# A change to a kernel

A Trainium2 kernel in raw Bass. Each change is traced through the code before it is run; then its result is given, and at the end why.

## The inputs

From the reference program:

~~~python
D_MODEL = 1024
BATCH = 1
SEQ = 512
DEPTH = 1
DEC_BATCH = 1
DEC_SEQ = 256
PAST_LEN = 128
SSM_EXPAND = 2
D_INNER = SSM_EXPAND * D_MODEL
SSM_HEAD_DIM = 64
SSM_HEADS = D_INNER // SSM_HEAD_DIM
SSM_GROUPS = 8
HEADS_PER_GROUP = SSM_HEADS // SSM_GROUPS
D_STATE = 128
CONV_K = 5
CHUNK = 128
CONV_CH = D_INNER + 2 * SSM_GROUPS * D_STATE
DT_MIN = 1e-3
DT_MAX = 1e-1
POOL_WIDTH = D_MODEL
POOL_WINDOWS = (2, 4, 8, 16)
POOL_GROUPS = len(POOL_WINDOWS)
POOL_GROUP_DIM = POOL_WIDTH // POOL_GROUPS
N_EXPERTS = 16
CAPACITY_FACTOR = 2
EXPERT_FF = 2816
EPS = 1e-6
IN_COLS = D_INNER + CONV_CH + 2 * SSM_HEADS + POOL_WIDTH + 2 * D_MODEL
kernel_name = "hybrid_ssd_pool_ec_encoder"
~~~

The reference program's inputs, by name, type and shape:

~~~text
x_prompt: float32 [1, 512, 1024]
x_sample: float32 [1, 256, 1024]
norm_mix_w: float32 [1, 1024]
w_in: float32 [1, 1024, 9280]
conv_w: float32 [1, 5, 4096]
conv_b: float32 [1, 4096]
dt_bias_f: float32 [1, 32]
dt_bias_b: float32 [1, 32]
a_log_f: float32 [1, 32]
a_log_b: float32 [1, 32]
d_skip: float32 [1, 32]
ssm_norm_w: float32 [1, 2048]
w_ssm_out: float32 [1, 2048, 1024]
w_pool: float32 [1, 4, 256, 256]
pool_scale: float32 [1, 1024]
w_o: float32 [1, 1024, 1024]
norm_ffn_w: float32 [1, 1024]
w_router: float32 [1, 1024, 16]
w_gate: float32 [1, 16, 1024, 2816]
w_up: float32 [1, 16, 1024, 2816]
w_down: float32 [1, 16, 2816, 1024]
norm_final_w: float32 [1024]
~~~

## The kernel

This version passes the check below. Parts that the changes do not touch are left out, as marked.

~~~python
from contextlib import ExitStack
import concourse.bass as bass
from concourse import mybir
F32 = mybir.dt.float32
F32R = mybir.dt.float32r
I32 = mybir.dt.int32
U32 = mybir.dt.uint32
ALU = mybir.AluOpType
ACT = mybir.ActivationFunctionType
AX_X = mybir.AxisListType.X
P = 128
D = 1024
KD = D // P
SEQS = (512, 256)
T = sum(SEQS)
NT = T // P
NTP = SEQS[0] // P
G = 8
H = 4
HD = 64
GW = H * HD
NH = 2 * G * H
TAPS = 5
CONV_IN = 2 + SEQS[0] + 4 + SEQS[1] + 2
CONV_OUT = CONV_IN - (TAPS - 1)
# ... lines 26 to 35 left out
E = 16
# ... lines 37 to 39 left out
FT = 2816 // P
# ... lines 41 to 48 left out
LOG_TERMS = 9
DEC = 3
STATE_STEPS = ((0, 3), (1, 2), (2, 1), (4, 5))
STATE_FROM = (None, 0, 1, None)
# ... lines 53 to 62 left out
class Steps:
    def __init__(self, eng, sem, base=0):
        self.eng, self.sem, self.base, self.n = eng, sem, base, 0
    def __call__(self, ins):
        ins.then_inc(self.sem, 1)
        self.n += 1
        self.eng.wait_ge(self.sem, self.base + self.n)
class Alloc:
# ... lines 71 to 78 left out
    def sems(self, *names):
        return [self.sem(n) for n in names]
# ... lines 81 to 86 left out
def mixer(nc, block, signals, A, cst, acs, ys, us, gx, h2, xa, prob, idx, held, e_raw, s_eraw):
    with ExitStack() as ctx:
        a = Alloc(nc, ctx, signals)
        ident, tri_f, tri_b, ones, neg_half = cst
        h_hi, h_lo, edge, pscale, nw, fo, raw, wx_hi, wx_lo = held
        with ExitStack() as scan:
# ... lines 93 to 96 left out
            conv_tab = b.sb("conv_tab", [P, G, 4 * (TAPS + 1)])
            skip_tab = b.sb("skip_tab", [P, G, H])
            with ExitStack() as first:
# ... lines 100 to 104 left out
                wdt = e.sb("wdt", [P, KD, NH])
                nmix = e.sb("nmix", [P, KD])
                ssq_x = e.sb("ssq_x", [P, NT])
                rstd_x = e.sb("rstd_x", [P, NT])
                bias = e.sb("bias", [P, NH])
                alog = e.sb("alog", [P, NH])
                ea = e.sb("ea", [P, NH])
                v, r, ex, z, q, p, dt, dA, acum, tot = (e.sb(f"h_{n}", [P, NT, NH])
                                                        for n in ("v", "r", "e", "z", "q", "p", "dt", "dA", "acum", "tot"))
                dAd = e.sb("dAd", [P, 2, NT, G * H])
# ... lines 115 to 177 left out
        pdg = pdg_bank[:, 0:GW]
        p_bc = off_banks[:, 0:T]
        p_dt, p_f, p_b, p_tot = (t[:, 0:NT * NH].rearrange("p (c n) -> p c n", c=NT)
# ... lines 181 to 192 left out
        m_par, s_ysp, s_wh, s_wl = a.sems("m_par", "s_ysp", "s_wh", "s_wl")
        s_raw = a.sems("s_raw0", "s_raw1")
        m_up = a.sems("m_up0", "m_up1")
        s_yld = a.sems(*[f"s_yld{g}" for g in range(G - 1)])
        s_gt = a.sems("s_gt0", "s_gt1")
        s_yh, s_yl, s_yl7, s_ga, s_gb, s_mg, s_mh, s_ml = a.sems(
            "s_yh", "s_yl", "s_yl7", "s_ga", "s_gb", "s_mg", "s_mh", "s_ml")
        s_bc = a.sems(*[f"s_bc{i}" for i in range(DEC)])
        s_zero, s_go, s_cpar, s_fe, s_head = a.sems("s_zero", "s_go", "s_cpar", "s_fe", "s_head")
        m_fo = a.sems("m_fo0", "m_fo1")
        s_upz, s_win, s_edge, s_pool, s_ph, s_pl = a.sems(
            "s_upz", "s_win", "s_edge", "s_pool", "s_ph", "s_pl")
        s_proj, s_pad, s_tap0, s_tap, s_conv, s_tanh, s_u = a.sems("s_proj", "s_pad", "s_tap0", "s_tap", "s_conv", "s_tanh", "s_u")
        s_zt, s_zs = a.sems("s_zt", "s_zs")
        s_tr, s_xb, s_cbm, s_ct, s_xw = a.sems("s_tr", "s_xb", "s_cbm", "s_ct", "s_xw")
        s_ust, s_stm, s_st = a.sems("s_ust", "s_stm", "s_st")
        s_rel, s_seg, s_exp, s_wf, s_wb, s_m, s_y = a.sems("s_rel", "s_seg", "s_exp", "s_wf", "s_wb", "s_m", "s_y")
        s_ycs, s_yc, s_yz = a.sems("s_ycs", "s_yc", "s_yz")
        s_sq, s_rs, s_yn, s_yt, s_yte = a.sems("s_sq", "s_rs", "s_yn", "s_yt", "s_yte")
        s_wo = [None, None, *a.sems(*[f"r_wo{k}" for k in range(2, KD)])]
        s_x, s_xa, s_h2 = (a.sems(f"{n}0", f"{n}1") for n in ("r_x", "r_xa", "r_h2"))
        m_c, m_n, m_pr, m_pr2, s_woh, s_wol, s_wrn, s_init = a.sems(
            "r_c", "r_n", "r_pr", "r_pr2", "r_woh", "r_wol", "r_wrn", "r_init")
        s_o, s_x2, s_sq2, s_rs2, s_h, s_t, s_ht, s_l, s_mx, s_nb, s_e, s_den, s_pr = a.sems(
            "r_o", "r_x2", "r_sq", "r_rs", "r_h", "r_t", "r_ht", "r_l", "r_mx", "r_nb", "r_e", "r_den", "r_prob")
        s_pb, s_pt, s_cp, s_ch, s_picks, s_ia, s_idx = a.sems("c_pb", "c_pt", "c_cp", "c_ch", "c_picks", "c_ia", "c_idx")
        m_x = a.sems(*[f"m_x{c}" for c in range(NT)])
        m_small, m_const, m_acs, m_ident, m_nmix, s_wdn, s_rb = a.sems(
            "m_small", "m_const", "m_acs", "m_ident", "m_nmix", "s_wdn", "s_rb")
        m_xT = a.sems(*[f"m_xT{k}" for k in range(KD)])
# ... lines 223 to 229 stand in the diff
        shares = (*((0, *part) for part in parts), *((k, 0, T) for k in range(1, KD)))
        def by_group(t):
            return t.rearrange("p c (g x) -> p g c x", g=G)
        def by_dir(t, d):
            return t.rearrange("p c (g d h) -> p c g d h", g=G, d=2)[:, :, :, d, :]
        def is0(g):
            return g == 0
        def weight(g, m):
            if m < 2:
                return m if g == 0 else 8 * g - 2 + m
            return 8 * g + m if g == 0 else 8 * g + m - 2
# ... lines 241 to 295 left out
        def _(sp):
# ... lines 297 to 304 left out
            load_xT(2)
            sp.dma_start(ident[:], A["ident"]).then_inc(m_ident, 16)
            for c in range(NT - 1):
# ... lines 308 to 314 stand in the diff
                sp.dma_start(raw[:, n % 2, 0:width(n)], src).then_inc(s_raw[n % 2], 16)
            def load_fill(k):
                q, i = (POOL_ORDER[k // 2], k % 2) if k < 8 else ((k - 8) // 4, (2, 4, 3, 5)[(k - 8) % 4])
# ... lines 318 to 323 stand in the diff
            sp.dma_start(bias[:], A["dt_bias"].partition_broadcast(P)).then_inc(m_const, 16)
            sp.dma_start(alog[:], A["a_log"].partition_broadcast(P)).then_inc(m_const, 16)
            sp.dma_start(tri_f[:], A["tri_f"]).then_inc(m_const, 16)
            sp.dma_start(tri_b[:], A["tri_b"]).then_inc(m_const, 16)
            sp.dma_start(skip_tab[:], A["d_skip"]).then_inc(m_par, 16)
            sp.dma_start(edge[:].rearrange("p q n -> p (q n)"), A["edge"].partition_broadcast(P)).then_inc(m_par, 16)
            for m in range(4, 6):
                load(weight(0, m), A["w_x"][0, m])
            for g in range(1, G):
                load(weight(g, 0), A["w_x"][g, 0])
                load(weight(g, 1), A["w_x"][g, 1])
                for m in range(2, 6):
                    load(weight(g, m), A["w_x"][g, m])
# ... lines 337 to 378 left out
        def _(pool):
            def load_bc(gs, c):
                if not (is0(gs) and c < DEC):
                    pool.wait_ge(s_y, 6 * gs + (c - DEC + 1))
                elif c == 0:
# ... lines 384 to 387 left out
            def ssd(gs):
# ... lines 389 to 391 left out
                pool.sem_inc(s_go, 1)
                for lo, hi in ((0, NTP), (NTP, NT)):
                    col = chunk_col(lo)
                    ins = pool.tensor_copy(ct[:, lo:hi, :].rearrange("p c n -> p (c n)"),
                                           u[:, 3, col:col + (hi - lo) * P])
                ins.then_inc(s_ct, 1)
# ... lines 398 to 400 left out
                for c in range(NT):
# ... lines 402 to 410 left out
                    pool.tensor_tensor(mat[:, c], cbm[:, c, 0, :].unsqueeze(1).to_broadcast([P, H, P]),
                                       head_tab[:, gs, DT, c, 0:H].unsqueeze(2).to_broadcast([P, H, P]), ALU.mult)\
# ... lines 413 to 419 left out
            def group_rstd(gs):
                pool.wait_ge(s_sq, 6 * gs + NT)
                pool.sem_inc(s_go, 1)
                rs = Steps(pool, s_rs, 2 * gs)
                rs(pool.tensor_scalar(ssq[:], ssq[:], 1.0 / GW, EPS, ALU.mult, ALU.add))
# ... lines 425 to 435 left out
                for lo, hi, at in ((0, SEQS[0], POOL_AT[0]), (SEQS[0], T, POOL_AT[1])):
                    pool.dma_start(up[n % 2][:, :, at:at + hi - lo],
                                   us[2 * q:2 * q + 2, :, lo:hi].rearrange("i p t -> p i t")).then_inc(m_up[n % 2], 16)
# ... lines 439 to 454 stand in the diff
                ssd(gs)
                rest(gs)
            pool.wait_ge(s_u, 4 * G)
# ... lines 458 to 460 left out
            pool.sem_inc(s_go, 1)
# ... lines 462 to 473 left out
            pool.sem_inc(s_go, 1)
# ... lines 475 to 486 left out
            pool.sem_inc(s_go, 1)
# ... lines 488 to 490 left out
            pool.sem_inc(s_go, 1)
            pool.tensor_tensor(wr[:], wr[:], nffn_c[:].unsqueeze(2).to_broadcast([P, KD, E]), ALU.mult).then_inc(s_wrn, 1)
            pool.wait_ge(s_proj, summed(2 * KD - 1))
            pool.sem_inc(s_go, 1)
# ... lines 495 to 497 left out
            for t in range(NT):
                pool.wait_ge(s_sq2, t + 1)
                rs = Steps(pool, s_rs2, 2 * t)
                rs(pool.tensor_scalar(ssq_r[:, t:t + 1], ssq_r[:, t:t + 1], 1.0 / D, EPS, ALU.mult, ALU.add))
                rs(pool.tensor_tensor(rstd_r[:, t:t + 1], ssq_r[:, t:t + 1], neg_half[:, 0:1], ALU.pow))
        @block.scalar
        def _(act):
            def high(n):
                act.wait_ge(s_raw[n % 2], 16 * (n // 2 + 1))
                if before(n):
                    act.wait_ge(s_proj, before(n))
                act.activation(unit(n, 0), raw[:, n % 2, 0:width(n)], ACT.Copy).then_inc(s_wh, 1)
# ... lines 510 to 530 left out
            def pool_out(q, i):
# ... lines 532 to 534 left out
                act.activation(out_buf[out_slot(n)], pp[n % 2][:, 0:T], ACT.Copy,
                               scale=pscale[:, 2 * q + i:2 * q + i + 1]).then_inc(s_fe, 1)
# ... lines 537 to 549 left out
            def first_tap(g, j):
# ... lines 551 to 555 left out
                act.activation(u[:, j, :], pad[:, j % 2, 0:CONV_OUT], ACT.Identity,
                               scale=conv_tab[:, g, w0:w0 + 1], bias=conv_tab[:, g, w0 + TAPS:w0 + TAPS + 1])\
                   .then_inc(s_tap0, 1)
            def tanh_conv(g, j):
                act.wait_ge(s_conv, 4 * g + (j + 1))
                if not (is0(g) and j < 2):
                    act.wait_ge(s_u, 4 * g + (j - 1))
                act.activation(th[:, j % 2, :], u[:, j, :], ACT.Tanh).then_inc(s_tanh, 1)
# ... lines 564 to 578 left out
            def span(gs, c):
                act.wait_ge(s_bc[c % DEC], 16 * NT // DEC * gs + 16 * (c // DEC + 1))
                act.wait_ge(s_head, 1)
                for h in range(H):
                    ins = act.activation(dec[:, c % DEC, 0, h, :], dec[:, c % DEC, 0, h, :], ACT.Relu,
                                         scale=-1.0, bias=head_tab[:, gs, ACUM, c, h:h + 1])
                ins.then_inc(s_rel, 1)
            def decay(gs, c):
                act.wait_ge(s_seg, 6 * gs + (c + 1))
                act.activation(dec[:, c % DEC, 0], dec[:, c % DEC, 0], ACT.Exp, scale=-1.0).then_inc(s_exp, 1)
# ... lines 589 to 604 left out
            def y_high(g):
# ... lines 606 to 608 left out
                for i in range(2):
                    act.activation(y_hi[g][:, i, :], y_lo[g][:, i, :].bitcast(F32), ACT.Copy,
                                   scale=nw[:, 2 * g + i:2 * g + i + 1]).then_inc(s_yh, 1)
            def y_high_turned(c):
                g = G - 1
                act.wait_ge(s_yt, 6 * g + (c + 1))
                for i in range(2):
                    ins = act.activation(y_hi[g][:, i, c * P:(c + 1) * P], pyt7[c % 2][:, i * P:(i + 1) * P], ACT.Copy,
                                         scale=nw[:, 2 * g + i:2 * g + i + 1])
                ins.then_inc(s_yte, 1)
# ... lines 619 to 804 left out
            def softmax_exp(t):
                act.wait_ge(s_nb, 1 if t < NTP else 2)
                act.activation(prob[:, t, :], p_l[:, t * E:(t + 1) * E], ACT.Exp, bias=mxl[:, t:t + 1],
                               scale=rstd_r[:, t:t + 1], accum_out=den[:, t:t + 1]).then_inc(s_e, 1)
            def sums_out(lo, hi):
                for d, sign in enumerate((1.0, -1.0)):
                    rows_d = slice(d * G * H, (d + 1) * G * H)
                    ins = act.activation(acT[rows_d, lo:hi].rearrange("r c l -> r (c l)"), p_T[rows_d, 0:(hi - lo) * P],
                                         ACT.Copy, scale=sign)
                ins.then_inc(s_copy, 1)
            act.dma_start(nmix[:], A["norm_mix"]).then_inc(m_nmix, 16)
            def first_high(k):
                act.wait_ge(m_xT[k], 16)
                act.activation(h_hi[:, k, :], hT[:, k, :], ACT.Copy, scale=nmix[:, k:k + 1]).then_inc(s_hh, 1)
# ... lines 819 to 821 left out
            act.wait_ge(m_nmix, 16)
            first_high(0)
            high(weight(0, 0))
            high(weight(0, 1))
# ... lines 826 to 834 left out
                act.activation(rb[:, lo:hi], p_bc[:, lo:hi], ACT.Copy).then_inc(s_rb, 1)
            for i, (k, lo, hi) in enumerate(shares):
                act.wait_ge(s_hT, i + 1)
# ... lines 838 to 846 stand in the diff
            high(weight(0, 5))
            to_pad(0, 2)
            first_tap(0, 2)
# ... lines 850 to 861 stand in the diff
            sums_out(NTP, NT)
            act.wait_ge(s_copy, 2)
# ... lines 864 to 876 stand in the diff
                both(g, g - 1, g - 2 if g > 1 else None)
            last(G - 1, G - 2)
            for t in range(NTP):
# ... lines 880 to 892 left out
        def _(pe):
            def channels(g, j, part):
                if part == 0:
                    if j >= 2:
                        pe.wait_ge(s_pad, 4 * g + (j - 1))
                    elif not is0(g):
                        pe.wait_ge(s_zs, 2 * g + (j - 1))
                    pe.wait_ge(s_wl, weight(g, j) + 1)
                rows(j, weight(g, j), part)
# ... lines 902 to 909 left out
            def fill(k, part):
                if part == 0:
                    if k < EARLY:
                        pe.wait_ge(s_pad, 4 * (k // 2 + 1) + 3 + k % 2)
                    elif k < EARLY + 2:
# ... lines 915 to 932 left out
            def gate_rows(g, c):
                j, part = (4, c) if c < NTP else (5, c - NTP)
                if part == 0:
# ... lines 936 to 939 left out
                    pe.wait_ge(s_wl, weight(g, 5) + 1)
# ... lines 941 to 991 left out
            def turn_y(gy, c):
# ... lines 993 to 997 left out
                elif c == 0 if gy == G - 1 else gy + c:
# ... lines 999 to 1003 left out
            def both(g, gs, gy):
                f = 2 * (g - 1)
                for c in range(NT):
# ... lines 1007 to 1012 stand in the diff
                states(gs, 0)
                channels(g, 2, 1)
                states(gs, 1)
                channels(g, 2, 2)
                states(gs, 2)
                channels(g, 3, 0)
                states(gs, 3)
                channels(g, 3, 1)
                output(gs, 0)
                channels(g, 3, 2)
# ... lines 1023 to 1096 left out
            def keep_warm(n, to):
                for _ in range(n):
# ... lines 1099 to 1171 left out
            def pair(j0, lo, hi, k, waits):
                for j in (j0, j0 + 1):
# ... lines 1174 to 1177 left out
                        if lo <= n0 and n1 <= hi:
                            for i, (w, h) in enumerate(three(wx_hi, wx_lo, h_hi, h_lo)):
                                mm = pe.matmul(pp[j % 2][:, n0:n1], w[:, j % 2, k * P:(k + 1) * P], h[:, k, n0:n1],
                                               start=(k == 0 and i == 0), stop=(k == KD - 1 and i == 2))
# ... lines 1182 to 1188 stand in the diff
                pair(0, 0, T, k, lambda j: ((s_wl, weight(0, j) + 1),))
            pe.wait_ge(m_ident, 16)
            pe.wait_ge(s_rstd, 2)
            for lo, hi in parts:
                for c in range(lo // P, hi // P):
                    mm = pe.matmul(p_bc[:, c * P:(c + 1) * P], rstd_x[:, c:c + 1].to_broadcast([P, P]), ident[:],
                                   start=True, stop=True)
                mm.then_inc(s_rows, 1)
            pe.wait_ge(s_wdn, 1)
            for c in range(NT):
                for k in range(KD):
                    mm = pe.matmul(p_dt[:, c, :], hT[:, k, c * P:(c + 1) * P], wdt[:, k, :],
                                   start=(k == 0), stop=(k == KD - 1))
            mm.then_inc(s_dt, 1)
            for i, (k, lo, hi) in enumerate(shares):
                pe.wait_ge(s_hl, KD + i + 1)
                pair(2, lo, hi, k, lambda j: ((s_pad, j - 1), (s_wl, weight(0, j) + 1)))
            for c in range(NT):
# ... lines 1207 to 1215 stand in the diff
                    mm = pe.matmul(p_T[d * G * H:(d + 1) * G * H, c * P:(c + 1) * P], dAd[:, d, c, :], w[:],
                                   start=True, stop=True)
            mm.then_inc(s_cumT, 1)
            channels(1, 0, 0)
            pe.wait_ge(s_copy, 1)
            for c in range(NTP, NT):
                for d, w in enumerate((tri_f, tri_b)):
                    mm = pe.matmul(p_T[d * G * H:(d + 1) * G * H, (c - NTP) * P:(c - NTP + 1) * P], dAd[:, d, c, :],
# ... lines 1224 to 1231 stand in the diff
            residual()
        @block.vector
        def _(dve):
            def low(n):
                dve.wait_ge(s_wh, n + 1)
                dve.tensor_tensor(unit(n, 1), raw[:, n % 2, 0:width(n)], unit(n, 0).bitcast(F32), ALU.subtract)\
                   .then_inc(s_wl, 1)
            sums = Steps(dve, s_win)
            def pool_sum(n, s):
# ... lines 1241 to 1250 left out
                sums(dve.tensor_tensor(dst[:, :, 0:length], src[:, :, 0:length], src[:, :, shift:shift + length],
                                       ALU.add))
            def pool_in(n):
# ... lines 1254 to 1258 left out
                for at, length in zip(POOL_AT, SEQS):
                    left = src[:, :, at - half:at]
                    ins = dve.tensor_tensor(left, left, edge[:, q, 0:half].unsqueeze(1).to_broadcast([P, 2, half]),
                                            ALU.mult)
                    if half > 1:
                        right = src[:, :, at + length - 2 * half + 1:at + length - half]
                        ins = dve.tensor_tensor(right, right,
                                                edge[:, q, half:w - 1].unsqueeze(1).to_broadcast([P, 2, half - 1]),
                                                ALU.mult)
                ins.then_inc(s_edge, 1)
                dve.wait_ge(s_edge, n + 1)
                for at, lo, length in zip(POOL_AT, (0, SEQS[0]), SEQS):
                    ins = dve.scalar_tensor_tensor(out=pooled[1 - q % 2][:, :, lo:lo + length],
                                                   in0=src[:, :, at - half:at - half + length], scalar=1.0 / w,
                                                   in1=src_in[:, :, at:at + length], op0=ALU.mult, op1=ALU.subtract)
                ins.then_inc(s_pool, 1)
# ... lines 1275 to 1278 left out
            def conv(g, j, k0=1, k1=TAPS):
                w0 = j * (TAPS + 1)
                for k in range(k0, k1):
                    if k == 1:
                        dve.wait_ge(s_tap0, 4 * g + (j + 1))
                    else:
                        dve.wait_ge(s_tap, (TAPS - 2) * (4 * g + j) + k - 1)
                    ins = dve.scalar_tensor_tensor(out=u[:, j, :], in0=pad[:, j % 2, k:k + CONV_OUT],
                                                   scalar=conv_tab[:, g, w0 + k:w0 + k + 1], in1=u[:, j, :],
                                                   op0=ALU.mult, op1=ALU.add)
                    ins.then_inc(s_tap if k < TAPS - 1 else s_conv, 1)
            def silu(g, j):
                dve.wait_ge(s_tanh, 4 * g + (j + 1))
                dve.wait_ge(s_conv, 4 * g + (j + 1))
                dve.scalar_tensor_tensor(out=u[:, j, :], in0=th[:, j % 2, :], scalar=1.0, in1=u[:, j, :],
                                         op0=ALU.add, op1=ALU.mult).then_inc(s_u, 1)
            def gate(g, j):
                lo, hi = (0, NTP) if j == 4 else (NTP, NT)
                dve.wait_ge(s_zt, 2 * g + (j - 3))
                flat = zs[:, lo:hi, :].rearrange("p c w -> p (c w)")
                dve.scalar_tensor_tensor(out=flat, in0=flat, scalar=1.0, in1=pp[j % 2][:, 0:(hi - lo) * GW],
                                         op0=ALU.add, op1=ALU.mult).then_inc(s_zs, 1)
            def y_low(g):
                for i in range(2):
                    dve.wait_ge(s_yh, 2 * g + i + 1)
                    dve.scalar_tensor_tensor(out=y_lo[g][:, i, :], in0=y_lo[g][:, i, :].bitcast(F32),
                                             scalar=nw[:, 2 * g + i:2 * g + i + 1], in1=y_hi[g][:, i, :].bitcast(F32),
                                             op0=ALU.mult, op1=ALU.subtract).then_inc(s_yl, 1)
            def y_low_turned(c):
                g = G - 1
                dve.wait_ge(s_yte, 6 * g + (c + 1))
                for i in range(2):
                    ins = dve.scalar_tensor_tensor(out=y_lo[g][:, i, c * P:(c + 1) * P], in0=pyt7[c % 2][:, i * P:(i + 1) * P],
                                                   scalar=nw[:, 2 * g + i:2 * g + i + 1],
                                                   in1=y_hi[g][:, i, c * P:(c + 1) * P].bitcast(F32),
                                                   op0=ALU.mult, op1=ALU.subtract)
                ins.then_inc(s_yl7, 1)
# ... lines 1316 to 1318 left out
            def merged_in(i):
                t_a, t_b, mx = (gt[:, i % 2, x, :] for x in range(3))
                dve.wait_ge(s_gt[i % 2], 16 * (i // 2 + 1))
                dve.scalar_tensor_tensor(out=t_b, in0=t_b, scalar=1.0, in1=mx, op0=ALU.add, op1=ALU.mult)\
                   .then_inc(s_gb, 1)
                dve.wait_ge(s_proj, summed(2 * i + 1))
                dve.scalar_tensor_tensor(out=t_a, in0=t_a, scalar=1.0, in1=pp[i % 2][:, 0:T],
                                         op0=ALU.add, op1=ALU.mult).then_inc(s_ga, 1)
            def merged_out(i):
# ... lines 1328 to 1330 left out
                dve.tensor_tensor(t_a, t_a, t_b, ALU.add).then_inc(s_mg, 1)
# ... lines 1332 to 1337 left out
            def masked_cb(gs, c):
# ... lines 1339 to 1341 left out
                dve.tensor_tensor(cbm[:, c, 0, :], pcb[c % 2], tri_f[:], ALU.mult)
                dve.tensor_tensor(cbm[:, c, 1, :], pcb[c % 2], tri_b[:], ALU.mult).then_inc(s_cbm, 1)
            def weighted(gs, c):
                dve.wait_ge(s_wf, 6 * gs + (c + 1))
                for h in range(H):
                    ins = dve.scalar_tensor_tensor(out=mat[:, c, h, :], in0=cbm[:, c, 1, :],
                                                   scalar=head_tab[:, gs, DT, c, H + h:H + h + 1], in1=mat[:, c, h, :],
                                                   op0=ALU.mult, op1=ALU.add)
                ins.then_inc(s_wb, 1)
            def spans(gs, c):
                dve.wait_ge(s_rel, 6 * gs + (c + 1))
                for h in range(H):
                    ins = dve.scalar_tensor_tensor(out=dec[:, c % DEC, 0, h, :], in0=dec[:, c % DEC, 1, h, :],
                                                   scalar=head_tab[:, gs, ACUM, c, H + h:H + h + 1],
                                                   in1=dec[:, c % DEC, 0, h, :], op0=ALU.add, op1=ALU.max)
                ins.then_inc(s_seg, 1)
# ... lines 1358 to 1361 left out
            def carry(gs, k):
# ... lines 1363 to 1369 left out
                for d, c in enumerate(STATE_STEPS[k]):
                    ins = dve.tensor_tensor(heads(stt[:, d, :]), heads(st[:, STATE_FROM[k], d, :]),
                                            per_head(head_tab[:, gs, DC, c, d * H:(d + 1) * H]), ALU.mult)
                ins.then_inc(s_stm, 1)
                dve.wait_ge(s_stm, 2 * gs + k)
                dve.tensor_tensor(st[:, k], stt[:], pstate[k % 2], ALU.add).then_inc(s_st, 1)
            N_YCS = sum(2 + (c in FWD_STATE) + (c in BWD_STATE) - 1 for c in range(NT))
            def combine(gs, c, ycs):
# ... lines 1378 to 1380 left out
                for d in dirs:
                    ins = dve.tensor_tensor(heads(off[:, d, :]), heads(poff[:, d, :]),
                                            per_head(head_tab[:, gs, DS, c, d * H:(d + 1) * H]), ALU.mult)
                ins.then_inc(s_ycs, 1)
# ... lines 1385 to 1388 left out
                dve.tensor_tensor(y[:, c, :], y[:, c, :], off[:, dirs[-1], :], ALU.add).then_inc(s_yc, 1)
# ... lines 1390 to 1393 left out
            def normed(gs):
                dve.wait_ge(s_rs, 2 * gs + 2)
                dve.wait_ge(s_yz, 6 * gs + NT)
                for c in range(NT):
                    ins = dve.tensor_scalar(y[:, c, :], y[:, c, :], rstd[:, c:c + 1], None, ALU.mult)
                ins.then_inc(s_yn, 1)
# ... lines 1400 to 1557 left out
            def add(t):
# ... lines 1559 to 1565 left out
                dve.tensor_tensor(x2[:, t % 2, :], p_o[t % 2][:], xin[:, t % 2, :], ALU.add).then_inc(s_x2, 1)
# ... lines 1567 to 1575 left out
            def softmax(part, between=None):
# ... lines 1577 to 1586 left out
                dve.reciprocal(den[:, lo:hi], den[:, lo:hi]).then_inc(s_den, 1)
                dve.wait_ge(s_den, part + 1)
                if part:
                    dve.tensor_tensor(pblk[:, :, 32:ROWS], prob[:, lo:hi, :],
                                      den[:, lo:hi].unsqueeze(2).to_broadcast([P, hi - lo, E]), ALU.mult).then_inc(s_pb, 1)
                dve.tensor_tensor(prob[:, lo:hi, :], prob[:, lo:hi, :],
                                  den[:, lo:hi].unsqueeze(2).to_broadcast([P, hi - lo, E]), ALU.mult).then_inc(s_pr, 1)
            ch = Steps(dve, s_ch)
            def chosen(part):
                return ((slice(0, E), SEQS[0], CAPS[0]), (slice(32, ROWS), SEQS[1], CAPS[1]))[part]
            def values(part):
                r, n, _ = chosen(part)
# ... lines 1599 to 1602 left out
            def top(part, i):
                r, n, _ = chosen(part)
                ch(dve.max(tops[r, 8 * i:8 * i + 8], (left if i else pt)[r, 0:n]))
            def found(part, i):
                r, n, _ = chosen(part)
                ch(dve.max_index(place[r, 8 * i:8 * i + 8], tops[r, 8 * i:8 * i + 8], (left if i else pt)[r, 0:n]))
            def dropped(part, i):
                r, n, _ = chosen(part)
# ... lines 1611 to 1616 left out
            def numbered(part):
                r, _, cap = chosen(part)
                dve.tensor_scalar(picks[r, 0:cap], place[r, 0:cap], float(part * SEQS[0]), None, ALU.add).then_inc(s_picks, 1)
            def residual():
                add(0)
                add(1)
                norm(0)
                norm(1)
                add(2)
                norm(2)
                add(3)
# ... lines 1628 to 1631 left out
                add(4)
# ... lines 1633 to 1637 left out
                add(5)
# ... lines 1639 to 1651 left out
            def first_low(k):
                dve.wait_ge(s_hh, k + 1)
                dve.scalar_tensor_tensor(out=h_lo[:, k, :], in0=hT[:, k, :], scalar=nmix[:, k:k + 1],
                                         in1=h_hi[:, k, :].bitcast(F32), op0=ALU.mult, op1=ALU.subtract).then_inc(s_hl, 1)
            def scaled_to_pad(j):
                dve.wait_ge(s_proj, projected(0, j))
                dve.wait_ge(s_zero, 1)
                dve.wait_ge(s_rb, 2)
# ... lines 1660 to 1665 stand in the diff
            low(weight(0, 1))
            for k in range(1, KD):
                first_low(k)
            dve.wait_ge(s_ssq, NT)
            for i in range(len(shares) + 1):
                if i < len(shares):
# ... lines 1672 to 1674 left out
                    dve.scalar_tensor_tensor(out=hn[:, k, lo:hi], in0=hT[:, k, lo:hi], scalar=nmix[:, k:k + 1],
# ... lines 1676 to 1680 left out
                if i:
                    k, lo, hi = shares[i - 1]
                    dve.wait_ge(s_hh, KD + i)
                    dve.tensor_tensor(h_lo[:, k, lo:hi], hn[:, k, lo:hi], h_hi[:, k, lo:hi].bitcast(F32), ALU.subtract)\
# ... lines 1685 to 1749 stand in the diff
                both(g, g - 1)
            last(G - 1)
            residual()
        return prepared, (*((sem, 16 * NT // 2) for sem in (*s_xa, *s_h2)), (s_idx, 1), (m_pr, 16), (m_pr2, 16))
def experts(nc, block, signals, cleared, mixed, A, cst, raw, s_raw, h2, xa, idx, outs):
    with ExitStack() as ctx:
# ... lines 1756 to 1780 left out
        s_wh, s_wl, s_gu, s_dn, s_hid, s_t, s_hl, s_xl, s_ye, s_free = a.sems(
            "e_wh", "e_wl", "e_gu", "e_dn", "e_hid", "e_t", "e_hl", "e_xl", "e_ye", "e_free")
        s_tg, s_sg, s_hh, s_ig, s_is, s_g, s_xt, s_xh, s_sc, s_aff = a.sems(
            "e_tg", "e_sg", "e_hh", "e_ig", "e_is", "e_g", "e_xt", "e_xh", "e_sc", "e_aff")
        s_go = a.sem("e_go")
        f_x = a.sems(*[f"f_x{t}" for t in range(NT)])
        f_n, f_io, f_off, f_g, f_y, f_row, f_rsq, f_fin, f_sq, f_rs, f_o, f_out, f_put = a.sems(
# ... lines 1788 to 1807 left out
        def _(sp):
# ... lines 1809 to 1835 left out
        def _(pool):
            def gather(e):
                pool.tensor_copy(idx_g[:], idx[:, e:e + 1]).then_inc(s_ig, 1)
                pool.wait_ge(s_ig, e + 1)
                pool.sem_inc(s_go, 1)
# ... lines 1841 to 1846 left out
            def scatter(e):
# ... lines 1848 to 1850 left out
                pool.sem_inc(s_go, 1)
                pool.indirect_dma_start(xa, bass.IndirectOffsetOnAxis(ap=idx_s[:, 0:1], axis=0), ye[:], None,
                                        compute_op=ALU.add).then_inc(s_sc, 16)
                pool.wait_ge(s_sc, 16 * e + 16)
                pool.sem_inc(s_free, 1)
            listed(pool)
            pool.sem_inc(s_free, 1)
# ... lines 1858 to 1866 left out
            pool.tensor_scalar(idx_o[:], idx_o[:], -SEQS[0], None, ALU.add).then_inc(f_off, 1)
            scatter(E - 2)
            pool.indirect_dma_start(xg[:], None, xa, bass.IndirectOffsetOnAxis(ap=idx_g[:, 0:1], axis=0)).then_inc(f_g, 16)
            for t in range(NT):
                pool.wait_ge(f_sq, t + 1)
                rs = Steps(pool, f_rs, 2 * t)
# ... lines 1873 to 1881 left out
            pool.sem_inc(s_go, 1)
# ... lines 1883 to 1888 left out
        def _(act):
            def high(e, u, k):
                n = NU * e + u
                if k == 0:
                    act.wait_ge(s_raw[n % RAW], 16 * (n // RAW + 1))
                    act.wait_ge(s_gu, n + 1)
                if k == 2:
                    act.wait_ge(s_dn, n + 1)
                lo, hi, at = pieces(UNITS[u])[k]
                act.activation(wh[:, n % 2, at:at + hi - lo], raw[:, n % RAW, lo:hi], ACT.Copy).then_inc(s_wh, 1)
# ... lines 1899 to 1959 left out
            act.sem_inc(s_ye, 1)
            act.sem_inc(s_wh, W0)
# ... lines 1962 to 1970 left out
        def _(dve):
            def low(e, u, k):
                n = NU * e + u
                lo, hi, at = pieces(UNITS[u])[k]
                to = slice(at, at + hi - lo)
                dve.wait_ge(s_wh, 3 * n + (W0 + k + 1))
                dve.tensor_tensor(wl[:, n % 2, to], raw[:, n % RAW, lo:hi], wh[:, n % 2, to].bitcast(F32),
                                  ALU.subtract).then_inc(s_wl, 1)
# ... lines 1979 to 2036 left out
            def summed(half):
# ... lines 2038 to 2041 left out
                dve.scalar_tensor_tensor(out=xg[:, cols], in0=p_y[0:SLOTS, cols], scalar=aff[:, E - 1:E], in1=xg[:, cols],
                                         op0=ALU.mult, op1=ALU.add).then_inc(f_row, 1)
# ... lines 2044 to 2048 left out
            dve.sem_inc(s_wl, W0)
            dve.sem_inc(s_hid, 2)
            dve.sem_inc(s_hl, 2)
            dve.sem_inc(s_xl, 1)
# ... lines 2053 to 2059 left out
        def _(pe):
# ... lines 2061 to 2139 left out
            pe.sem_inc(s_gu, 2)
            pe.sem_inc(s_dn, 2)
            pe.sem_inc(s_t, 2)
# ... lines 2143 to 2151 left out
def build(nc, A, outs):
# ... lines 2153 to 2158 left out
    with ExitStack() as signals, ExitStack() as ctx, nc.Block() as block:
# ... lines 2160 to 2163 left out
        with ExitStack() as early:
# ... lines 2165 to 2167 left out
            pscale = f.sb("pscale", [P, KD])
            nw = f.sb("nw", [P, 2 * G])
# ... lines 2170 to 2175 left out
        s_raw = a.sems(*[f"e_raw{i}" for i in range(RAW)])
# ... lines 2177 to 2180 left out
def kernel(**inputs):
# ... lines 2182 to 2204 left out
    conv_tab = np.concatenate([cx, cb, cc], axis=2).transpose(3, 1, 2, 0).reshape(P, G, -1)
    nw = w["ssm_norm_w"][0].reshape(G, 2, P).transpose(2, 0, 1)
    skip = np.broadcast_to(w["d_skip"][0].reshape(1, G, H), (P, G, H))
    gate = w["w_gate"][0].reshape(E, KD, P, FT, P)
# ... lines 2209 to 2256 left out
    A = {k[3:]: nc.dram_tensor(k, v.shape, _mybir.dt.from_np(v.dtype), kind="ExternalInput").ap()
         for k, v in arrays.items()}
# ... lines 2259 to 2262 left out
~~~

## The check

Each version is built for the chip and then run in the instruction-level simulator with its race detector on. The run must end, and the outputs must be finite and agree with the reference within bounds. A version can fail by a data race, a semaphore race, a deadlock, NaN or inf, wrong values, a read of memory that it has not written, or a refusal by the build. The simulator fills memory that was never written with NaN and refuses most reads of bytes that still belong to an earlier tile. The race detector takes semaphore waits and drains, with what follows from them, as order. Queue order serves between TensorE's matmuls and transposes, except in the row-tile case below; on another engine it does not order a compute instruction's write after an earlier compute instruction's read, whatever the distance. It also counts as data races, when nothing orders them, two engines on one PSUM bank and 32-partition quadrant, reads included; two matmuls from different row tiles of one tiling mode into one bank and quadrant; and two Pool instructions in which different Q7 cores both read or both write the same 16 partitions, the cores being counted from each operand's start partition. A wait on an engine's compute instruction covers its earlier compute instructions. Most reads of SBUF or PSUM bytes last written under another tensor's name are refused, padding included.

## Change 1, to the kernel above

~~~diff
--- before.py
+++ after.py
@@ -223,7 +223,7 @@
         s_ssq, s_rstd, s_rows, s_hT = a.sems("s_ssq", "s_rstd", "s_rows", "s_hT")
         s_dt, s_dve, s_act, s_cum, s_cumT, s_copy = a.sems("s_dt", "s_dve", "s_act", "s_cum", "s_cumT", "s_copy")
         s_hh, s_hl = a.sems("s_hh", "s_hl")
-        s_neg, s_absv, s_ones, s_dA, s_de = a.sems("s_neg", "s_absv", "s_ones", "s_dA", "s_de")
+        s_neg, s_absv, s_ones, s_dA, s_de, s_log = a.sems("s_neg", "s_absv", "s_ones", "s_dA", "s_de", "s_log")
         prepared = (*m_x, *m_xT, m_small, m_const, m_ident, m_nmix, s_wdn, s_rb, s_ssq, s_rstd, s_rows, s_hT, s_dt, s_dve, s_act, s_cum, s_cumT, s_copy,
                     s_hh, s_hl, s_neg, s_absv, s_ones, s_dA, s_de, m_par, s_head, s_zero, s_cpar)
         parts = ((0, SEQS[0]), (SEQS[0], T))
@@ -308,7 +308,6 @@
                 load_x(c)
                 load_xT(c + 3)
             load_x(NT - 1)
-            sp.dma_start(wdt[:], A["w_dt"]).then_inc(m_small, 16)
             def load(n, src):
                 if n >= 2:
                     sp.wait_ge(s_wl, n - 1)
@@ -318,6 +317,7 @@
                 load(fill_weight(k), A["w_g"][q, i])
             for m in range(2, 4):
                 load(weight(0, m), A["w_x"][0, m])
+            sp.dma_start(wdt[:], A["w_dt"]).then_inc(m_small, 16)
             sp.dma_start(conv_tab[:], A["conv_tab"]).then_inc(m_par, 16)
             sp.dma_start(pscale[:], A["pool_scale"]).then_inc(m_par, 16)
             sp.dma_start(nw[:], A["ssm_norm"]).then_inc(m_par, 16)
@@ -439,16 +439,38 @@
             pool.memset(ones[:], 1.0).then_inc(s_ones, 1)
             pool.memset(neg_half[:], -0.5).then_inc(s_neg, 1)
             pool.memset(pad, 0.0).then_inc(s_zero, 1)
-            pool.wait_ge(m_nmix, 16)
-            pool.wait_ge(m_small, 16)
-            pool.sem_inc(s_go, 1)
-            pool.tensor_tensor(wdt[:], wdt[:], nmix[:].unsqueeze(2).to_broadcast([P, KD, NH]), ALU.mult).then_inc(s_wdn, 1)
             pool.wait_ge(s_ssq, NT)
             pool.sem_inc(s_go, 1)
             row = Steps(pool, s_rstd)
             row(pool.tensor_scalar(ssq_x[:], ssq_x[:], 1.0 / D, EPS, ALU.mult, ALU.add))
             pool.wait_ge(s_neg, 1)
             row(pool.tensor_tensor(rstd_x[:], ssq_x[:], neg_half[:], ALU.pow))
+            pool.wait_ge(m_nmix, 16)
+            pool.wait_ge(m_small, 16)
+            pool.sem_inc(s_go, 1)
+            pool.tensor_tensor(wdt[:], wdt[:], nmix[:].unsqueeze(2).to_broadcast([P, KD, NH]), ALU.mult).then_inc(s_wdn, 1)
+            pool.wait_ge(m_par, 80)
+            pool.sem_inc(s_go, 1)
+            pool.tensor_scalar(conv_tab[:], conv_tab[:], 0.5, None, ALU.mult).then_inc(s_cpar, 1)
+            pool.tensor_scalar(pscale[:], pscale[:], 0.5, None, ALU.mult).then_inc(s_cpar, 1)
+            pool.tensor_scalar(nw[:], nw[:], 0.5, None, ALU.mult).then_inc(s_cpar, 1)
+            log = Steps(pool, s_log)
+            pool.wait_ge(s_act, 1)
+            log(pool.tensor_scalar(ea[:], ea[:], -1.0, None, ALU.mult))
+            pool.wait_ge(s_dve, 5)
+            log(pool.tensor_tensor(q[:], z[:], z[:], ALU.mult))
+            log(pool.tensor_scalar(p[:], q[:], 1.0 / (2 * LOG_TERMS - 1), 1.0 / (2 * LOG_TERMS - 3), ALU.mult, ALU.add))
+            for k in range(LOG_TERMS - 3, 0, -1):
+                log(pool.tensor_tensor(p[:], p[:], q[:], ALU.mult))
+                log(pool.tensor_scalar(p[:], p[:], 1.0 / (2 * k + 1), None, ALU.add))
+            log(pool.tensor_tensor(p[:], p[:], q[:], ALU.mult))
+            log(pool.tensor_scalar(p[:], p[:], 1.0, 2.0, ALU.add, ALU.mult))
+            log(pool.tensor_tensor(p[:], p[:], z[:], ALU.mult))
+            log(pool.tensor_tensor(dt[:], p[:], r[:], ALU.add))
+            pool.tensor_tensor(dA[:], dt[:], ea[:].unsqueeze(1).to_broadcast([P, NT, NH]), ALU.mult).then_inc(s_dA, 1)
+            pool.wait_ge(s_dA, 1)
+            for d in range(2):
+                pool.tensor_copy(dAd[:, d].rearrange("p c (g h) -> p c g h", g=G), by_dir(dA[:], d)).then_inc(s_dA, 1)
             for c in range(DEC):
                 load_bc(0, c)
             for gs in range(G - 1):
@@ -838,9 +860,12 @@
                 act.activation(h_hi[:, k, lo:hi], hn[:, k, lo:hi], ACT.Copy).then_inc(s_hh, 1)
                 if i in (1, 2):
                     high(weight(0, i + 1))
-            act.wait_ge(m_const, 64)
-            act.activation(ea[:], alog[:], ACT.Exp).then_inc(s_act, 1)
-            act.wait_ge(s_cpar, 2)
+                if i == 5:
+                    act.wait_ge(m_const, 64)
+                    act.activation(ea[:], alog[:], ACT.Exp).then_inc(s_act, 1)
+                    act.wait_ge(s_absv, 1)
+                    act.activation(ex[:], ex[:], ACT.Exp).then_inc(s_act, 1)
+            act.wait_ge(s_cpar, 1)
             first_tap(0, 0)
             first_tap(0, 1)
             high(weight(0, 4))
@@ -850,12 +875,13 @@
             tanh_conv(0, 0)
             to_pad(0, 3)
             first_tap(0, 3)
-            act.wait_ge(s_absv, 1)
-            act.activation(ex[:], ex[:], ACT.Exp).then_inc(s_act, 1)
             tanh_conv(0, 1)
             tanh_z(0, 4)
             high(weight(1, 0))
+            tanh_conv(0, 2)
             tanh_z(0, 5)
+            tanh_conv(0, 3)
+            high(weight(1, 1))
             act.wait_ge(s_cumT, 1)
             sums_out(0, NTP)
             act.wait_ge(s_cumT, 2)
@@ -864,13 +890,10 @@
             for d in range(2):
                 act.dma_start(acs.rearrange("(g d h) t -> d g h t", g=G, d=2)[d],
                               acT[d * G * H:(d + 1) * G * H].rearrange("r c l -> r (c l)")).then_inc(m_acs, 16)
-            tanh_conv(0, 2)
             act.wait_ge(s_de, 1)
             act.activation(v[:], v[:], ACT.Exp).then_inc(s_act, 1)
             act.activation(z[:], acum[:], ACT.Exp).then_inc(s_act, 1)
             act.activation(q[:], tot[:], ACT.Exp).then_inc(s_act, 1)
-            tanh_conv(0, 3)
-            high(weight(1, 1))
             act.wait_ge(s_cpar, 3)
             act.wait_ge(m_acs, 32)
             for g in range(1, G):
@@ -1007,6 +1030,8 @@
                     turn(gs, c)
                     if g > 1 or c >= 3:
                         channels(g, c // 3, c % 3)
+                    elif c == 1:
+                        channels(g, 0, 2)
                     if gy is not None:
                         turn_y(gy, c)
                 channels(g, 2, 0)
@@ -1182,7 +1207,7 @@
                     if k == KD - 1:
                         mm.then_inc(s_proj, 1)
             pe.wait_ge(s_ones, 1)
-            for _ in range(36):
+            for _ in range(22):
                 pe.matmul(pp[0][:, 0:P], ones[:], ones[:], start=True, stop=True)
             for k in range(KD):
                 pe.wait_ge(s_hl, k + 1)
@@ -1207,9 +1232,9 @@
                 gate_rows(0, c)
             pe.wait_ge(m_const, 64)
             pe.wait_ge(s_dA, 3)
-            for c in range(NT):
-                for t, w in ((p_f, tri_f), (p_b, tri_b), (p_tot, ones)):
-                    mm = pe.matmul(t[:, c, :], w[:], dA[:, c, :], start=True, stop=True)
+            for t, w in ((p_f, tri_f), (p_b, tri_b), (p_tot, ones)):
+                mm = pe.matmul(t.rearrange("p c n -> p (c n)"), w[:], dA[:].rearrange("p c n -> p (c n)"),
+                               start=True, stop=True)
             mm.then_inc(s_cum, 1)
             for c in range(NTP):
                 for d, w in enumerate((tri_f, tri_b)):
@@ -1224,8 +1249,8 @@
                                    w[:], start=True, stop=True)
             mm.then_inc(s_cumT, 1)
             channels(1, 0, 1)
-            channels(1, 0, 2)
             pe.wait_ge(s_copy, 2)
+            pe.wait_ge(s_de, 1)
             for g in range(1, G):
                 both(g, g - 1, g - 2 if g > 1 else None)
             last(G - 1, G - 2)
@@ -1660,6 +1685,21 @@
                 dve.tensor_tensor(pad[:, j, 2:2 + SEQS[0]], pp[j][:, 0:SEQS[0]], rb[:, 0:SEQS[0]], ALU.mult)
                 dve.tensor_tensor(pad[:, j, 6 + SEQS[0]:6 + T], pp[j][:, SEQS[0]:T], rb[:, SEQS[0]:T], ALU.mult)\
                    .then_inc(s_pad, 1)
+            chain = Steps(dve, s_dve)
+            def step_sizes():
+                dve.wait_ge(s_dt, 1)
+                dve.wait_ge(m_const, 64)
+                for c in range(NT):
+                    ins = dve.scalar_tensor_tensor(out=v[:, c, :], in0=p_dt[:, c, :], scalar=rstd_x[:, c:c + 1],
+                                                   in1=bias[:], op0=ALU.mult, op1=ALU.add)
+                chain(ins)
+                dve.scalar_tensor_tensor(out=ex[:], in0=v[:], scalar=-1.0, in1=v[:], op0=ALU.mult, op1=ALU.min)                   .then_inc(s_absv, 1)
+                chain(dve.tensor_scalar(r[:], v[:], 0.0, None, ALU.max))
+            def quotient():
+                dve.wait_ge(s_act, 2)
+                chain(dve.tensor_scalar(z[:], ex[:], 2.0, None, ALU.add))
+                chain(dve.reciprocal(p[:], z[:]))
+                chain(dve.tensor_tensor(z[:], ex[:], p[:], ALU.mult))
             dve.wait_ge(m_nmix, 16)
             first_low(0)
             low(weight(0, 0))
@@ -1685,65 +1725,40 @@
                        .then_inc(s_hl, 1)
                 if i in (2, 3):
                     low(weight(0, i))
-            dve.wait_ge(m_par, 80)
-            dve.tensor_scalar(pscale[:], pscale[:], 0.5, None, ALU.mult).then_inc(s_cpar, 1)
-            dve.tensor_scalar(conv_tab[:], conv_tab[:], 0.5, None, ALU.mult).then_inc(s_cpar, 1)
-            dve.tensor_scalar(nw[:], nw[:], 0.5, None, ALU.mult).then_inc(s_cpar, 1)
-            dve.wait_ge(s_cpar, 3)
+                if i == 6:
+                    step_sizes()
+                if i == 7:
+                    quotient()
+            dve.wait_ge(s_cpar, 1)
             conv(0, 0)
             low(weight(0, 4))
             low(weight(0, 5))
             conv(0, 1)
-            dve.wait_ge(s_dt, 1)
-            dve.wait_ge(m_const, 64)
-            chain = Steps(dve, s_dve)
-            for c in range(NT):
-                ins = dve.scalar_tensor_tensor(out=v[:, c, :], in0=p_dt[:, c, :], scalar=rstd_x[:, c:c + 1], in1=bias[:],
-                                               op0=ALU.mult, op1=ALU.add)
-            chain(ins)
-            dve.scalar_tensor_tensor(out=ex[:], in0=v[:], scalar=-1.0, in1=v[:], op0=ALU.mult, op1=ALU.min)\
-               .then_inc(s_absv, 1)
-            chain(dve.tensor_scalar(r[:], v[:], 0.0, None, ALU.max))
             silu(0, 0)
-            dve.wait_ge(s_act, 2)
-            chain(dve.tensor_scalar(z[:], ex[:], 2.0, None, ALU.add))
-            chain(dve.reciprocal(p[:], z[:]))
-            chain(dve.tensor_tensor(z[:], ex[:], p[:], ALU.mult))
-            chain(dve.tensor_tensor(q[:], z[:], z[:], ALU.mult))
-            chain(dve.tensor_scalar(p[:], q[:], 1.0 / (2 * LOG_TERMS - 1), None, ALU.mult))
-            for k in range(LOG_TERMS - 2, 0, -1):
-                chain(dve.scalar_tensor_tensor(out=p[:], in0=p[:], scalar=1.0 / (2 * k + 1), in1=q[:],
-                                               op0=ALU.add, op1=ALU.mult))
-            chain(dve.scalar_tensor_tensor(out=p[:], in0=p[:], scalar=1.0, in1=z[:], op0=ALU.add, op1=ALU.mult))
-            chain(dve.scalar_tensor_tensor(out=dt[:], in0=p[:], scalar=2.0, in1=r[:], op0=ALU.mult, op1=ALU.add))
-            dve.scalar_tensor_tensor(out=dA[:], in0=dt[:], scalar=-1.0,
-                                     in1=ea[:].unsqueeze(1).to_broadcast([P, NT, NH]),
-                                     op0=ALU.mult, op1=ALU.mult).then_inc(s_dA, 1)
-            dve.wait_ge(s_dA, 1)
-            for d in range(2):
-                dve.tensor_copy(dAd[:, d].rearrange("p c (g h) -> p c g h", g=G), by_dir(dA[:], d)).then_inc(s_dA, 1)
+            conv(0, 2)
+            silu(0, 1)
+            conv(0, 3)
+            gate(0, 4)
+            low(weight(1, 0))
+            silu(0, 2)
+            silu(0, 3)
+            gate(0, 5)
+            low(weight(1, 1))
+            dve.wait_ge(s_dA, 3)
             dve.tensor_copy(head_tab[:, :, DT], by_group(dt[:]))
-            low(weight(1, 0))
-            gate(0, 4)
-            silu(0, 1)
-            conv(0, 2)
             dve.wait_ge(s_cum, 1)
             dve.tensor_copy(by_dir(acum[:], 0), by_dir(p_f, 0))
             dve.tensor_copy(by_dir(acum[:], 1), by_dir(p_b, 1))
             chain(dve.tensor_copy(tot[:], p_tot))
             dve.tensor_tensor(v[:], tot[:], acum[:], ALU.subtract).then_inc(s_de, 1)
             dve.tensor_copy(head_tab[:, :, ACUM], by_group(acum[:]))
-            silu(0, 2)
-            conv(0, 3)
             dve.wait_ge(s_act, 3)
             chain(dve.tensor_tensor(p[:], v[:], dt[:], ALU.mult))
             dve.tensor_copy(head_tab[:, :, DTDE], by_group(p[:]))
             dve.wait_ge(s_act, 5)
             dve.tensor_copy(head_tab[:, :, DS], by_group(z[:]))
             dve.tensor_copy(head_tab[:, :, DC], by_group(q[:])).then_inc(s_head, 1)
-            silu(0, 3)
-            low(weight(1, 1))
-            gate(0, 5)
+            dve.wait_ge(s_cpar, 3)
             dve.wait_ge(m_acs, 32)
             dve.wait_ge(s_head, 1)
             for g in range(1, G):
~~~

### Trace

1. The hunks, in order.
- A semaphore `s_log` is added. It is not in the `prepared` tuple.
- SP: the `wdt` load moves behind the loads of weights (0,2) and (0,3), still on `m_small`.
- Pool: `rstd_x` now precedes the `wdt` scaling. Pool takes over the three halvings (`s_cpar`), the negation of `ea`, the log series on `q`, `p`, `dt`, then `dA` and `dAd` (`s_dA`).
- ACT: both Exp calls move into the shares loop at i == 5. The wait becomes `s_cpar` 1, and the tanh calls and `high(weight(1,1))` are reordered.
- PE: `channels(1,0,2)` moves into `both(1,...)` at c == 1. Warm-up goes from 36 to 22. The cumulative sums become three matmuls of 6·64 = 384 columns. A wait on `s_de` 1 is added.
- DVE: `step_sizes` runs at i == 6 and `quotient` at i == 7. The series is removed, and conv, silu, gate and low are reordered.

2. Count of shares: `parts` gives 2 and k = 1..7 gives 7, so 9. The DVE loop runs i = 0..9 and the ACT loop i = 0..8. Both special indices are reached.

3. Could the front loops deadlock? DVE `step_sizes` at i = 6 waits for `s_dt` 1. PE signals it after `s_wdn` 1, `s_rows`, and the passes `pair(0,...)` for k = 0..7, which need `s_hl` 1..8 and `s_wl` for weights (0,0) and (0,1). DVE has produced all of these before its shares loop. `s_wdn` needs Pool: `s_ssq` NT, `m_nmix`, `m_small`. SP must reach the `wdt` load behind weights n = 2 and 3. `load` for n = 2 waits for `s_wl` 1 and for n = 3 `s_wl` 2, which `low(weight(0,0))` and `low(weight(0,1))` give before the loop. That closes.

4. ACT i = 5 waits for `m_const` 64, the SP loads behind n = 3, and then `s_absv` 1 from DVE's i = 6 body. DVE at i = 6 first writes share 6 of `hn`, then at `if i:` waits `s_hh` for KD + 6 = 14, before `step_sizes`. ACT's `s_hh` count after share index 5 is 8 + 6 = 14, and the increment stands before `if i == 5`. So DVE passes, step_sizes runs, and `s_absv` is given. At i = 7 DVE waits for `s_hh` 15: ACT share 6 needs `s_hT` 7, given in DVE's i = 6 body. ACT finishes Exp, then reaches it. `quotient` waits `s_act` 2, already given. No cycle.

5. SP order: `m_const` loads come behind `wdt` and the `m_par` loads, all unblocked after n = 3. Weights (0,4) and (0,5) follow. Is `m_const` 64 four loads? bias, alog, tri_f, tri_b: 4·16. `m_par` 80: conv_tab, pscale, nw, skip_tab, edge: 5·16. Both match.

6. PSUM of `p_dt`: is `p_bc` = `off_banks[:, 0:T]` shared with it? The binding lines of the `t` sources are left out. PE writes `p_dt` after `p_bc` as before. DVE reads `p_dt` earlier than before, while PE runs `pair(2,...)` on `pp[0]` and `pp[1]`, as the rows and pads do; the next writer of that family is `p_f` and others after `s_dA` 3, which follows `s_dve` 5 on Pool, after DVE's read.

7. Pool's counts. DVE chain: v gives 1, r gives 2, z 3, reciprocal 4, z 5. Pool waits `s_dve` 5, so z, r and the chain's earlier steps are complete. `tot` later makes 6 and p 7. `ea`: ACT writes it with `s_act` 1; Pool's in-place negation waits for 1. Can `s_act` 1 be met only by `ea`? ACT issues ea, then ex, in order, so yes.

8. Series arithmetic. LOG_TERMS = 9: p = q/17 + 1/15; k = 6..1: p = p·q + 1/(2k+1), giving 1/13 down to 1/3. Then p·q, (p+1)·2, ·z, + r. Old: p = q/17, k = 7..1: (p + 1/(2k+1))·q, from 1/15 to 1/3. Then (p+1)·z, ·2 + r. These are equal. `ea` negated times `dt` gives the old −dt·ea.

9. Hazards on p and q. DVE wrote p in the reciprocal and read it in the z step, complete at 5. Pool writes q and p after that. ACT later writes q from `tot` after `s_de`, which follows `s_cum`, PE's `s_dA` 3, hence Pool's completion. v is rewritten after. DVE `chain(p = v·dt)`: Pool's reads of p precede `s_dA`, covered by `dve.wait_ge(s_dA, 3)`. `head_tab[DT]` reads `dt` after the same wait.

10. Pool step order. Every series step is through `Steps` with a wait; the last, `dt`, is waited before `dA`; `dA` increments `s_dA` and is waited before the copies. The `to_broadcast` operand `ea` is SBUF, legal on Pool. `tensor_copy` on Pool into `dAd`: the two copies write different d slices. Both read `dA`: each operand starts at partition 0, so each Q7 core touches only its own 16 partitions.

11. `s_cpar`: formerly DVE, pscale first and ACT waiting 2. Now conv_tab is first, ACT and DVE wait 1. All increments come from Pool in order. `s_cpar` 3 is waited by ACT before g = 1 and by DVE before its loop. Does any earlier reader of `pscale` or `nw` exist? `pool_out` and `y_high` are in both/last. `m_par` 80 is not waited by DVE any more; it covered `skip_tab` and `edge`. `edge` is read in `pool_in`, behind DVE's `s_cpar` 3, which follows Pool's `m_par` 80. Pool reads `skip_tab` in its own program, after the wait. Consistent.

12. Does the halving on Pool precede `s_cpar` use by ACT while Pool waits for anything circular? Pool before it: `m_par` 80 needs SP, unblocked after n = 3. Pool then waits `s_act` 1 and `s_dve` 5, both from steps 3 and 4. No circle.

13. `m_const` for `tri_f`: PE still waits. `acum` and `ones`: `pe.wait_ge(s_ones, 1)` stands. The matmul: `t.rearrange("p c n -> p (c n)")` on a view built from `t[:, 0:NT*NH]`, contiguous; 384 fp32 = 1536 bytes, under one 2 KiB bank if the tile starts at a bank, as p_dt's 384 columns must share a similar tile. fp32 operands keep their dtypes. Each column is written once with `start=True`. Old code started per chunk likewise.

14. PSUM banks of `channels(1,0,2)`. Row j = 0 uses `pp[0]`. In both(1), the old c ≥ 3 channels are (1,1,*) in `pp[1]`, so part 2 at c = 1 precedes them. `s_proj` order: (1,0) completes at part 2, still before (1,1). But what waited on that completion? ACT `to_pad(1,0)` lies in both(1). DVE's `s_head` path before both does not need it. `low(weight(1,1))` needs `s_wh` from `high(weight(1,1))`, which waits `s_proj` of `before(n)`; n = 9, its formula is unprinted. The slot's former user may be in group 0, since PE must have `s_wl` of (1,1) before it multiplies (1,1).

15. Could `high(weight(1,1))`, now before `act.wait_ge(s_cumT, 1)`, circulate? raw n = 9 needs SP `load`, which waits `s_wl` 8, that is `low` of n = 7. weight numbering: (0,m≥2) = m, (0,0..1) = 0,1, (1,0) = 6, (1,1) = 7. So n = 7 waits `s_wl` 6 after low(0,5). Met: DVE gives low(0,4), low(0,5) early. `high(7)` needs its unit's former use; plausible slots end with group 0 weights. PE's group-0 rows (2, 3, gates 4, 5) all precede the `s_dA` wait. Fine.

16. ACT/DVE/PE cycle in group 0. ACT: first_tap(0,0), (0,1), high 4, [gap], tanh_conv(0,0), to_pad(0,3), first_tap(0,3), tanh_conv(0,1), tanh_z 4, high 6, tanh_conv(0,2), tanh_z 5, tanh_conv(0,3), high 7. DVE: conv0, low 4, low 5, conv1, silu0, conv2, silu1, conv3, gate4, low 6, silu2, silu3, gate5, low 7. `tanh_conv(0,2)` waits `s_conv` 3 and `s_u` 1; `tanh_conv(0,3)` waits `s_conv` 4 and `s_u` 2: silu0 and silu1 stand before. conv3 needs first_tap(0,3), which needs to_pad(0,3) into pad slot 1, after conv1 finished, earlier. silu(0,1) needs tanh_conv(0,1), behind first_tap(0,3), behind the PE rows 3; none needs silu1. gate4 needs tanh_z 4. silu2 needs tanh 2, which waits on nothing later. `s_wl` order: 6 is low'd before 7. Does high 6 need rows of group 0 gates? PE runs them with low 4 and low 5 given. No cycle.

17. Counting waits: silu increments `s_u` in order 0, 1, 2, 3; conv in 0, 1, 2, 3; `s_tap` threshold 3·(4g+j)+k−1 matches. `s_zs` 1 then 2 is as before. PE `channels(1,0,0)` waits `s_zs` 1 for `pp[0]`: gate4 stands before DVE's `s_dA` wait. In `channels(1,1,0)` `s_zs` 2 from gate5, also before.

18. Other counts: `s_act` is ea 1, ex 2, v 3, z 4, q 5; DVE waits 3 and 5. ACT's v needs `s_de` 1, DVE's after `s_cum`. PE signals `s_cum` without needing anything that ACT does behind its wait for `s_cumT` 1. ACT waits `s_cumT` 1 first, then `sums_out`, `s_copy` 1, PE, then 2. PE then needs `s_wl` for channels(1,0,*): low 6, present. No loop.

19. PE's new `s_de` wait guards `p_f`, `p_b`, `p_tot` against reuse in both(1). Since `s_de` follows the chain wait for `tot`, all three reads are over. DVE issues it before its `s_act` 3 wait, so PE can proceed. Formerly `channels(1,0,2)` sat here, harmless.

20. `s_act` 2 and ex: ACT Exp in place on `ex` waits `s_absv` 1; DVE reading v for r is only a read. z by ACT from `acum`: `s_de` is later than acum's copies. z's last Pool reader ended before `s_dA`; the chain through PE and DVE orders it. `ea`'s writer Pool is likewise ordered.

21. `rstd_x` is read by DVE in `step_sizes` without a Pool wait: DVE waits `s_dt` 1, and PE waited `s_rstd` 2 before. That is transitive. `bias` is under `m_const` 64. Pool's reads of `conv_tab` precede ACT's.

22. Is `s_log` cleared? `prepared` names semaphores reused or cleared later; `s_log` stays out, as do many others. It ends at 18 or so, and nothing else waits on it. A sem budget: the total is unseen; the names printed are near 190 for the mixer. The reuse through `signals` and `prepared`/`cleared` suggests a tight number, which the left-out lines decide.

23. Weighing. Every moved read has a wait that covers it. The riskiest new access is Pool's series on z and r, closed by `pool.wait_ge(s_dve, 5)`, next to the ACT wait for `s_absv` inside the loop, closed by `s_hh` being raised before it. The unseen semaphore total and PSUM aliasing in left-out lines leave some doubt. The forecast is that it passes.

Verdict before the run: it passes the check (chance of passing: 73 in 100).

### Result

The version passed the check. It also gave the right result on a Trainium2 chip.

## Why change 1 passed

A near version failed with a data race:

~~~text
PsumBankConflict: PSUM bank conflict (core 0): PE WRITE(pdg) and the earlier DVE READ(pdg) both use PSUM bank 5, partitions 0-31, and nothing orders them: the earlier instruction is DVE instruction #75 and engine PE is only synchronized with DVE instructions through #69.
Prior Instruction I-9486 : DVE TensorCopy out=[dt.float32@h_tot_set:[[384, 128], [1, 384]]] in=[dt.float32@pdg_set:[[512, 128], [1, 384]]]  update:S[s_dve]++1
[cut]
~~~

From that version to this one:

~~~diff
--- before.py
+++ after.py
@@ -1251,4 +1251,5 @@
             channels(1, 0, 1)
             pe.wait_ge(s_copy, 2)
+            pe.wait_ge(s_de, 1)
             for g in range(1, G):
                 both(g, g - 1, g - 2 if g > 1 else None)
~~~

The easiest place to break is the PSUM bank that `p_tot` shares with `pdg`. The near version's message names DVE instruction #75, I-9486, a TensorCopy to `h_tot_set` from `pdg_set` with `s_dve` +1. That is `chain(dve.tensor_copy(tot[:], p_tot))`. PE's later `pdg` write in bank 5 was synchronized with DVE only through #69, which is `silu(0, 3)`: counting back from #75, the two `acum` copies are #74 and #73, the `head_tab` copy of `dt` #72, `low(weight(1, 1))` #71 and `gate(0, 5)` #70.

In the earlier kernel, `silu(0, 2)`, `silu(0, 3)` and `low(weight(1, 1))` came after the `tot` copy. A PE wait on their increments therefore covered that read; with #69 a silu, likely it was one on `s_u`. The change moves all three ahead of the copy, so those waits no longer say anything about it.

Here PE runs `pe.wait_ge(s_de, 1)` before the `both` loop. DVE raises `s_de` on `v = tot - acum`, issued after `chain` has waited for the copy. The reads of `p_f` and `p_b` are earlier still on DVE, so they are covered too. The line is the only difference between the two versions.

The rule that two engines on one bank and quadrant need an order comes from the check and the message. The Trainium skill's PSUM page says the chip raises PSUM_COLLISION when such accesses meet. The near version on a chip: not run.

The trace in hindsight. Step 19 decided it: it ties `s_de` to the finished reads of the three sums, though it does not say that a wait on the moved silus had likely covered them before, and step 23 ranks another access as riskiest.

False: step 14, "n = 9", is n = 7, since `weight(1, 1)` = 8 - 2 + 1. Step 15, "raw n = 9 needs SP `load`, which waits `s_wl` 8", is n = 7 and `s_wl` 6, as its own later words say. Step 5, "`m_const` loads come behind `wdt` and the `m_par` loads", holds for only three of the five `m_par` loads: `skip_tab` and `edge` come after the `m_const` ones. Step 22's "18 or so" is loose rather than false; the exact count is 19 (3 + 12 + 4). Step 22, "near 190", is 152 printed mixer names.

The result settles the semaphore total and the bank aliasing left open. Steps 6, 11, 14, 15 and 22 rested partly on left-out lines.

To carry over. When work is moved ahead of a PSUM read on the same engine, check whether another engine's wait on that work was what covered the read, and find the wait that covers it before the bank's next write.
